# A change to a kernel

A Trainium2 kernel in raw Bass. Each change is traced through the code before it is run; then its result is given, and at the end why.

## The inputs

From the reference program:

~~~python
D_MODEL = 1024
BATCH = 1
SEQ = 2048
DEPTH = 1
CHUNK = 64
N_META = 16
Q_BLOCK = 128
MIX_WIDTH = D_MODEL
EPS = 1e-6
NEG = -1e30
DA_HEADS = 4
DA_WIDTH = MIX_WIDTH // 2
DA_V_DIM = DA_WIDTH // DA_HEADS
DA_HEAD_DIM = DA_V_DIM // 2
DA_QK = DA_HEADS * 2 * DA_HEAD_DIM
MLA_HEADS = 4
MLA_WIDTH = MIX_WIDTH - DA_WIDTH
MLA_V = MLA_WIDTH // MLA_HEADS
MLA_NOPE = 128
MLA_ROPE = 64
MLA_Q_RANK = D_MODEL // 4
MLA_KV_RANK = D_MODEL // 8
ROPE_THETA = 10000.0
IN_SIZES = (DA_QK, DA_QK, DA_WIDTH, MLA_Q_RANK, MLA_KV_RANK, MLA_ROPE)
IN_WIDTH = sum(IN_SIZES)
IN_SPLITS = tuple(int(s) for s in np.cumsum(IN_SIZES)[:-1])
D_FF = 4 * D_MODEL
kernel_name = "hymba_diffattn_mla_sandwich_block"
_drawn_inputs = setup_inputs
def setup_inputs(seed: int = 0) -> dict:
    key = jax.random.key(seed)
    ks = jax.random.split(key, 24)
    f32 = jnp.float32
    def nrm(k, shape, scale):
        return jax.random.normal(k, shape, f32) * scale
    def gain(k, shape):
        return 1.0 + 0.02 * jax.random.normal(k, shape, f32)
    return {
        "x": nrm(ks[0], (BATCH, SEQ, D_MODEL), 1.0),
        "meta_tokens": nrm(ks[1], (N_META, D_MODEL), 1.0),
        "g_attn_pre": gain(ks[2], (DEPTH, D_MODEL)),
        "w_in": nrm(ks[3], (DEPTH, D_MODEL, IN_WIDTH), D_MODEL ** -0.5),
        "da_lambda_q1": nrm(ks[4], (DEPTH, DA_HEAD_DIM), 0.1),
        "da_lambda_k1": nrm(ks[5], (DEPTH, DA_HEAD_DIM), 0.1),
        "da_lambda_q2": nrm(ks[6], (DEPTH, DA_HEAD_DIM), 0.1),
        "da_lambda_k2": nrm(ks[7], (DEPTH, DA_HEAD_DIM), 0.1),
        "g_da_sub": gain(ks[8], (DEPTH, DA_V_DIM)),
        "g_mla_q": gain(ks[9], (DEPTH, MLA_Q_RANK)),
        "w_mla_q_up": nrm(ks[10], (DEPTH, MLA_Q_RANK, MLA_HEADS * (MLA_NOPE + MLA_ROPE)), MLA_Q_RANK ** -0.5),
        "g_mla_kv": gain(ks[11], (DEPTH, MLA_KV_RANK)),
        "w_mla_kv_up": nrm(ks[12], (DEPTH, MLA_KV_RANK, MLA_HEADS * (MLA_NOPE + MLA_V)), MLA_KV_RANK ** -0.5),
        "w_o": nrm(ks[13], (DEPTH, MIX_WIDTH, D_MODEL), MIX_WIDTH ** -0.5),
        "g_attn_post": gain(ks[14], (DEPTH, D_MODEL)),
        "g_mlp_pre": gain(ks[15], (DEPTH, D_MODEL)),
        "w_ff1": nrm(ks[16], (DEPTH, D_MODEL, D_FF), D_MODEL ** -0.5),
        "w_ff2": nrm(ks[17], (DEPTH, D_FF, D_MODEL), D_FF ** -0.5),
        "g_mlp_post": gain(ks[18], (DEPTH, D_MODEL)),
    }
def setup_inputs(seed=0):
    import zlib
    import numpy as np
    out = dict(_drawn_inputs(seed))
    spreads = {}
    factors = {'g_da_sub': 26.389,
     'g_mla_q': 8.0,
     'g_mla_kv': 8.0,
     'g_attn_post': 10.396,
     'g_mlp_pre': 38.593,
     'g_mlp_post': 62.882,
     'da_lambda_k1': 4.626,
     'da_lambda_q2': 4.882}
    for name, (base, spread) in spreads.items():
        noise = np.random.default_rng([zlib.crc32(name.encode()), seed]).standard_normal(out[name].shape)
        drawn = base * np.exp(spread * noise) if base else spread * noise
        out[name] = __import__('jax').numpy.asarray(drawn.astype(out[name].dtype))
    for name, factor in factors.items():
        out[name] = (out[name] * factor).astype(out[name].dtype)
    return out
~~~

## The kernel

This version passes the check below. Parts that the changes do not touch are left out, as marked.

~~~python
import math
from contextlib import ExitStack
import numpy as np
import concourse.bass as bass
from concourse import mybir
F32 = mybir.dt.float32
F32R = mybir.dt.float32r
ALU = mybir.AluOpType
ACT = mybir.ActivationFunctionType
AX = mybir.AxisListType
P = 128
D = 1024
SEQ = 2048
META = 16
L = SEQ + META
CHUNK = 64
NT = SEQ // P
KD = D // P
# ... lines 19 to 21 left out
DA_H, DA_HD, DA_V = 4, 64, 128
MLA_H, NOPE, ROPE, MLA_V = 4, 128, 64, 128
QR, KVR = 256, 128
# ... lines 25 to 32 left out
LP = 2176
U0 = LP - L
R0, RP = 16, 2080
EVEN_CHUNKS = [(0, META + 3 * P)] + [(META + P * t, P * n) for t, n in ((3, 4), (7, 3), (10, 3), (13, 3))]
TILES = [(0, META)] + [(META + P * i, P) for i in range(NT)]
ds = bass.ds
def f32(ap):
    return ap.bitcast(F32)
def hold(engine, sem, value):
    engine.wait_ge(sem, value)
    engine.nop(nofuse=True)
def flat(ap):
    return ap.rearrange("a p n -> p (a n)")
def aligned(nc, ctx, name, shape, dt=F32, side="left"):
    n = math.prod(shape[1:])
    tile = ctx.enter_context(nc.sbuf_tensor(name, [shape[0], n + -n % (P if n >= P else 32)], dt, side=side))[:, 0:n]
    names = ["a", "b", "c", "d"][:len(shape) - 1]
    return tile if len(names) == 1 else tile.rearrange(f"p ({' '.join(names)}) -> p {' '.join(names)}", **dict(zip(names, shape[1:])))
class Memory:
    def __init__(self, nc, ctx, used):
        self.nc, self.ctx, self.used, self.sems = nc, ctx, used, []
# ... lines 54 to 56 left out
    def sb(self, name, shape, dt=F32):
        return aligned(self.nc, self.ctx, name, shape, dt)
    def ps(self, name, cols=512):
        return self.ctx.enter_context(self.nc.psum_tensor(name, [P, cols], F32))
    def sem(self, name):
        self.sems.append(self.nc.alloc_semaphore(name))
        return self.sems[-1]
# ... lines 64 to 69 left out
class Projection:
    def __init__(self, mem):
        self.w_hi, self.w_lo = (mem.sb(f"w_{s}", [P, 2, KD * P], F32R) for s in ("hi", "lo"))
        self.o_hi, self.o_lo = (mem.sb(f"o_{s}", [P, L], F32R) for s in ("hi", "lo"))
        self.stored = [mem.sem(f"qk_stored{q}") for q in range(len(EVEN_CHUNKS))]
        self.w_hi_ready, self.w_lo_ready = mem.sem("cv_w_hi_ready"), mem.sem("cv_w_lo_ready")
    def wait_stored(self, engine):
        for sem in self.stored:
            engine.wait_ge(sem, 32 * 2 * DA_W // P)
def in_proj(nc, io, scr, u_hi, u_lo, ident, g_col, eps, cv_w, up, shared):
# ... lines 80 to 83 left out
    w_hi, w_lo, o_hi, o_lo, stored = shared.w_hi, shared.w_lo, shared.o_hi, shared.o_lo, shared.stored
    with ExitStack() as ctx:
        mem = Memory(nc, ctx, io.used)
# ... lines 87 to 114 left out
        with nc.Block() as block:
            @block.sync
            def _(sp):
                def load(n):
# ... lines 119 to 121 left out
                    sp.dma_start(xt[0:rows, n % NX, :], io.meta if n == 0 else io.x[0, r0 - META:r0 - META + rows, :]).then_inc(x_loaded[n % NX], 16)
                def load_w(m, u):
                    sp.dma_start(w_raw[:, u], w_v[:, :, ds(m * P, P)]).then_inc(w_loaded[u], 16)
                def store(m):
                    for q, (c0, n) in enumerate(EVEN_CHUNKS):
                        sp.wait_ge(lo_ready, NQ * m + q + 1)
                        for src, dst in ((o_hi, scr.qk_hi), (o_lo, scr.qk_lo)):
                            sp.dma_start(flat(dst[ds(m, 1), :, c0:c0 + n]), f32(src[:, c0:c0 + n])).then_inc(stored[q], 16)
                def store_early(i):
                    m, c0, n, slot, o0 = early_place(i)
                    sp.wait_ge(lo_ready, i + 1)
                    for src, dst in ((o_hi, scr.qk_hi), (o_lo, scr.qk_lo)):
                        sp.dma_start(dst[m, :, c0:c0 + n], f32(src[:, o0:o0 + n])).then_inc(stored[slot], 16)
                load(0)
                load(1)
                sp.dma_start(ident[:, :], io.ident).then_inc(const_loaded, 16)
                sp.dma_start(g_col[:, :], io.g_attn_pre).then_inc(const_loaded, 16)
# ... lines 139 to 144 left out
                for i in range(len(EARLY)):
# ... lines 146 to 152 left out
                    if i == 5:
                        sp.wait_ge(xn_ready, NT + 1)
                        for at, c0, n in CV_COLS[0]:
                            sp.dma_start(cv_w[:, :, at:at + n], w_v[:, :, c0:c0 + n]).then_inc(cv_loaded, 16)
# ... lines 157 to 165 left out
            def _(pool):
# ... lines 167 to 169 left out
                pool.memset(eps[:, :], EPS).then_inc(eps_ready, 1)
# ... lines 171 to 179 left out
                pool.tensor_tensor(cv_w[:, :, :], cv_w[:, :, :], g_col[:, :].unsqueeze(2).broadcast_to([P, KD, CV_W]), ALU.mult).then_inc(cv_gained, 1)
            @block.scalar
            def _(act):
                def stats(n):
# ... lines 184 to 188 left out
                    act.activation(std[0:rows, v:v + 1], ssq[0:rows, v:v + 1], ACT.Sqrt,
                                   bias=eps[0:rows, :], scale=1.0 / D).then_inc(std_ready, 1)
                def high_of(n):
                    c0, rows = TILES[n]
                    act.wait_ge(xT_ready, n + 1)
                    act.activation(u_hi[:, :, c0:c0 + rows], turned(n % 2, rows), ACT.Copy).then_inc(uhi_ready, 1)
                def split(m, u):
# ... lines 196 to 198 left out
                    act.activation(weights(w_hi, u), w_raw[:, u], ACT.Copy).then_inc(w_hi_ready, 1)
                def early_high(i):
                    m, c0, n, slot, o0 = early_place(i)
                    act.wait_ge(sums_ready, i + 1)
                    if slot in SLOT[:i]:
                        act.wait_ge(stored[slot], 32)
                    act.activation(o_hi[:, o0:o0 + n], ps[i % 4][:, 0:n], ACT.Copy).then_inc(hi_ready, 1)
                def high(m):
                    for q, (c0, n) in enumerate(EVEN_CHUNKS):
                        act.wait_ge(sums_ready, NQ * m + q + 1)
                        act.wait_ge(stored[q], 32 * m)
# ... lines 210 to 236 left out
                act.activation(quarter_of([w_hi], 0), cv_w[:, 0:KD // 4], ACT.Copy).then_inc(shared.w_hi_ready, 1)
                high(NM - 1)
            @block.vector
            def _(dve):
# ... lines 241 to 254 left out
                def split(m, u):
                    dve.wait_ge(w_hi_ready, m + 1)
                    dve.tensor_tensor(weights(w_lo, u), w_raw[:, u], f32(weights(w_hi, u)), ALU.subtract).then_inc(w_lo_ready, 1)
# ... lines 258 to 288 left out
                dve.wait_ge(shared.w_hi_ready, 1)
                dve.tensor_tensor(quarter_of([w_lo], 0), cv_w[:, 0:KD // 4], f32(quarter_of([w_hi], 0)), ALU.subtract).then_inc(shared.w_lo_ready, 1)
# ... lines 291 to 323 left out
                    if i >= 4:
                        pe.wait_ge(lo_ready, i - 3)
                    sums(ps[i % 4], m, *EVEN_CHUNKS[q])
                    for n in range(AHEAD + STEP * i, AHEAD + STEP * (i + 1)):
                        if n <= NT:
                            turn(n)
                product(2, 0)
                product(3, 1)
                with pe.Fori(1, NM // 2 - 1) as j:
                    product(2 * j + 2, 0)
                    product(2 * j + 3, 1)
def quarter_of(w, q):
    return w[q // 2][:, q % 2].rearrange("p (k n) -> p k n", k=KD // 4)
# ... lines 337 to 343 stand in the diff
        mem = Memory(nc, ctx, io.used)
        w_hi = [shared.w_hi, mem.sb("cv_w_hi", [P, 2, KD * P], F32R)]
        w_lo = [shared.w_lo, mem.sb("cv_w_lo", [P, 2, KD * P], F32R)]
        trig, tmp = (mem.sb(f"cv_{s}", [P, 2, 2, ROPE]) for s in ("trig", "tmp"))
        cn, o_hi = f32(shared.o_hi[:, 0:2 * W]).rearrange("p (u n) -> p u n", u=2), shared.o_hi[:, 2 * W:4 * W].rearrange("p (u n) -> p u n", u=2)
        o_lo, v_out = shared.o_lo[:, 0:2 * W].rearrange("p (u n) -> p u n", u=2), f32(shared.o_lo[:, 2 * W:4 * W]).rearrange("p (u n) -> p u n", u=2)
        ssq = mem.sb("cv_ssq", [P, 2, 2])
        std = mem.sb("cv_std", [P, 2, 2])
        rstd = mem.sb("cv_rstd", [P, 2, 2])
        junk = v_out[:, 0, 0:QR]
        v_copied = mem.sem("cv_v_copied")
        v_stored = [mem.sem(f"cv_v_stored{u}") for u in range(2)]
# ... lines 356 to 358 left out
        w_hi_ready, w_lo_ready = shared.w_hi_ready, shared.w_lo_ready
        trig_loaded = [mem.sem(f"cv_trig_loaded{u}") for u in range(2)]
        sums_ready, ssq_ready, root_ready, rstd_ready = (mem.sem(f"cv_{s}_ready") for s in ("sums", "ssq", "root", "rstd"))
        rot_ready, cn_ready, cT_ready = (mem.sem(f"cv_{s}_ready") for s in ("rot", "cn", "cT"))
        latent_stored = [mem.sem(f"cv_latent_stored{u}") for u in range(2)]
        hi_ready, lo_ready = mem.sem("cv_hi_ready"), mem.sem("cv_lo_ready")
        w_read = mem.sem("cv_w_read")
        stored = [mem.sem(f"cv_stored{u}") for u in range(2)]
        N = len(TILES)
        KP = KD // NP
        with nc.Block() as block:
            @block.sync
            def _(sp):
                def load_trig(n):
# ... lines 373 to 375 left out
                    sp.dma_start(trig[0:rows, n % 2], io.trig_tm[r0:r0 + rows]).then_inc(trig_loaded[n % 2], 16)
# ... lines 377 to 379 left out
                for at, c0, n in CV_COLS[1]:
                    sp.dma_start(cv_w[:, :, at:at + n], w_in_rows(io)[:, :, c0:c0 + n]).then_inc(w_loaded, 16)
                for n, (r0, rows) in enumerate(TILES):
                    sp.wait_ge(cn_ready, n + 1)
                    sp.dma_start(scr.latent[r0:r0 + rows, :], cn[0:rows, n % 2, QR:QR + KVR]).then_inc(latent_stored[n % 2], 16)
                    sp.wait_ge(lo_ready, n + 1)
                    for src, dst in ((o_hi, scr.c_hi), (o_lo, scr.c_lo)):
                        sp.dma_start(dst[:, :, r0:r0 + rows], f32(src[:, n % 2]).rearrange("p (f t) -> p f t", f=4)[:, :, 0:rows]).then_inc(stored[n % 2], 16)
                    if n + 2 < N:
                        load_trig(n + 2)
                for n, (r0, rows) in enumerate(TILES):
                    if n % 2 and n // 2 <= QR // P:
# ... lines 392 to 401 stand in the diff
                pool.wait_ge(w_loaded, 16 * len(CV_COLS[1]))
                pool.tensor_tensor(cv_w[:, :, :], cv_w[:, :, :], g_col[:, :].unsqueeze(2).broadcast_to([P, KD, W]), ALU.mult).then_inc(w_gained, 1)
                pool.wait_ge(up.q_loaded, 16 * UP_Q_LOADS)
                for k in range(QR // P):
                    pool.tensor_scalar(up.q_raw[:, k], up.q_raw[:, k], up.g_q[:, k:k + 1], 1.0, ALU.mult, ALU.mult).then_inc(up.gained, 1)
                pool.wait_ge(up.kv_loaded, 16 * 3)
                for part in range(2):
                    pool.tensor_scalar(up.kv_raw[:, part], up.kv_raw[:, part], up.g_kv[:, :], 1.0, ALU.mult, ALU.mult).then_inc(up.gained, 1)
            @block.scalar
            def _(act):
                def split(g):
                    if g >= NP:
# ... lines 414 to 416 left out
                        else:
                            act.wait_ge(sums_ready, N)
                    q = g % NP
                    act.activation(quarter_of(w_hi, q), cv_w[:, q * KP:(q + 1) * KP], ACT.Copy).then_inc(w_hi_ready, 1)
                def stats(n):
# ... lines 422 to 431 left out
                    act.activation(std[0:rows, n % 2, 1:2], ssq[0:rows, n % 2, 1:2], ACT.Sqrt,
                                   bias=eps[0:rows, :], scale=1.0 / KVR).then_inc(root_ready, 1)
                def high(n):
                    rows = TILES[n][1]
                    act.wait_ge(cT_ready, n + 1)
                    if n >= 2:
                        act.wait_ge(stored[n % 2], 32 * (n // 2))
# ... lines 439 to 443 left out
                shared.wait_stored(act)
# ... lines 445 to 454 left out
                for n in range(N):
                    m, rows = N + n, TILES[n][1]
                    act.wait_ge(sums_ready, m + 1)
                    if n >= 2:
                        act.wait_ge(v_stored[n % 2], 16 * (n // 2))
                    act.activation(v_out[0:rows, n % 2], ps[m % 2][0:rows, :], ACT.Copy).then_inc(v_copied, 1)
            @block.vector
            def _(dve):
# ... lines 463 to 467 left out
                def normalise(n):
                    u, rows = n % 2, TILES[n][1]
                    kr, swapped = QR + KVR, QR + KVR + ROPE
                    dve.wait_ge(trig_loaded[u], 16 * (n // 2) + 16)
                    dve.wait_ge(ssq_ready, 2 * n + 2)
                    dve.tensor_tensor(tmp[0:rows, u, 0], ps[u][0:rows, kr:kr + ROPE], trig[0:rows, u, 0], ALU.mult).then_inc(rot_ready, 1)
# ... lines 474 to 478 left out
                    if n >= 2:
                        dve.wait_ge(cT_ready, n - 1)
                        dve.wait_ge(latent_stored[u], 16 * (n // 2))
# ... lines 482 to 495 left out
                shared.wait_stored(dve)
# ... lines 497 to 507 left out
            def _(pe):
                def product(m):
                    c0, rows = TILES[m % N]
                    if m >= N + 2:
                        pe.wait_ge(v_copied, m - 1 - N)
                    elif m >= 2:
                        pe.wait_ge(cn_ready, m - 1)
                    for k in range(KD):
                        if m % N == 0 and k % KP == 0:
                            pe.wait_ge(w_lo_ready, NP * (m // N) + k // KP + 1)
# ... lines 518 to 520 left out
                        if m == N - 1 and k % KP == KP - 1 and k < KD - 1:
                            t.then_inc(w_read, 1)
                    t.then_inc(sums_ready, 1)
                def turn(n):
# ... lines 525 to 527 left out
                        pe.wait_ge(lo_ready, n - 1)
                    for f in range(4):
                        t = pe.transpose(pt[n % 2][:, f * P:f * P + rows], cn[0:rows, n % 2, f * P:(f + 1) * P],
                                         ident[0:rows, 0:rows])
                    t.then_inc(cT_ready, 1)
                for n in range(N):
                    product(n)
                    if n:
                        turn(n - 1)
                product(N)
                turn(N - 1)
                for n in range(1, N):
                    product(N + n)
# ... lines 541 to 554 stand in the diff
    HALF = ROPE // 2
    if at < QR // P:
        k = at
        src = io.w_q_up[0, k * P:(k + 1) * P, :].rearrange("p (h n) -> p h n", h=MLA_H)
        to = up.q_raw[:, k]
        swapped = to[:, NQF + NR:WQ].rearrange("p (h n) -> p h n", h=MLA_H)
        for dst, part in ((to[:, 0:NQF].rearrange("p (h n) -> p h n", h=MLA_H), src[:, :, 0:NOPE]),
                          (to[:, NQF:NQF + NR].rearrange("p (h n) -> p h n", h=MLA_H), src[:, :, NOPE:NOPE + ROPE]),
                          (swapped[:, :, 0:HALF], src[:, :, NOPE + HALF:NOPE + ROPE]),
                          (swapped[:, :, HALF:ROPE], src[:, :, NOPE:NOPE + HALF])):
            sp.dma_start(dst, part).then_inc(up.q_loaded, 16)
    if at == QR // P:
        sp.dma_start(up.g_q[:, :], io.g_mla_q).then_inc(up.q_loaded, 16)
        src = io.w_kv_up[0].rearrange("p (h n) -> p h n", h=MLA_H)
        for part in range(2):
            sp.dma_start(up.kv_raw[:, part].rearrange("p (h n) -> p h n", h=MLA_H),
                         src[:, :, part * NOPE:part * NOPE + P]).then_inc(up.kv_loaded, 16)
        sp.dma_start(up.g_kv[:, :], io.g_mla_kv).then_inc(up.kv_loaded, 16)
def mla_up(nc, io, scr, ident, up, ahead, shared):
    KQ = QR // P
    NPC = SEQ // 512
    with ExitStack() as ctx:
# ... lines 577 to 599 stand in the diff
        stored = ahead.up_stored
        TURN_K, TURN_V = 0, 1 + KQ
        to_turn = [kv_raw[:, 0]] + [q_raw[:, k, 0:NQF] for k in range(KQ)] + [kv_raw[:, 1]]
        jobs = [("turn", n) for n in (1, 2, TURN_K)]
        for piece in range(NPC):
            jobs += [("rope", piece, p) for p in range(NR // P)]
            if piece == 0:
                jobs += [("fold", k) for k in range(KQ)]
            jobs += [("q", piece, h) for h in range(MLA_H)]
            if piece == 0:
                jobs += [("turn", TURN_V)]
            if piece in (1, 2):
# ... lines 612 to 627 left out
        def cols(piece):
            return slice(512 * piece, 512 * piece + 512)
        def folded(i):
            kind, n = jobs[i]
            if kind == "turn":
                return turned_hi[:, n], turned_lo[:, n]
            return w_hi[:, n, 0:NQF], w_lo[:, n, 0:NQF]
        def before(last):
            return max((i for i, b in enumerate(first_banks) for w in range(2 if jobs[i][0] == "rope" else 1)
                        if b + w <= last - NB), default=None)
        def slot(engine, i):
            if outs[i] >= NS:
                engine.wait_ge(stored[outs[i] % NS], 16 * (outs[i] // NS))
            return out[:, outs[i] % NS]
# ... lines 642 to 670 stand in the diff
                    else:
                        dst = (scr.mqr if kind == "rope" else scr.mq)[b, :, cols(a)]
                    sp.dma_start(dst, out[:, outs[i] % NS]).then_inc(stored[outs[i] % NS], 16)
                ahead.up_stores = [len(stores[u::NS]) for u in range(NS)]
            @block.gpsimd
            def _(pool):
                for r, i in enumerate(ropes):
                    dst = slot(pool, i)
                    pool.wait_ge(rot_ready, 2 * r + 2)
                    pool.tensor_tensor(dst, rot[:, r % 2, 0], rot[:, r % 2, 1], ALU.add).then_inc(taken["pool"], 1)
            @block.scalar
            def _(act):
                act.wait_ge(up.gained, KQ)
                act.activation(w_hi[:, :, NQF:WQ], q_raw[:, :, NQF:WQ], ACT.Copy).then_inc(rope_w_hi, 1)
                for i, (kind, *_) in enumerate(jobs):
                    if i in WO_AT:
# ... lines 687 to 691 left out
                        act.activation(wo_hi[:, :, :], wo_raw[:, part], ACT.Copy).then_inc(wo_hi_ready, 1)
# ... lines 693 to 695 left out
                    elif takers[i] == "act":
                        dst = slot(act, i)
                        act.wait_ge(sums_ready, i + 1)
                        act.activation(dst, at(i)[:, :], ACT.Copy).then_inc(taken["act"], 1)
            @block.vector
            def _(dve):
                dve.wait_ge(rope_w_hi, 1)
                dve.tensor_tensor(w_lo[:, :, NQF:WQ], q_raw[:, :, NQF:WQ], f32(w_hi[:, :, NQF:WQ]), ALU.subtract).then_inc(rope_w_lo, 1)
                for i, (kind, *args) in enumerate(jobs):
                    if i in WO_AT:
                        dve.wait_ge(wo_hi_ready, WO_AT[i] + 1)
                        dve.tensor_tensor(wo_lo[:, :, :], wo_raw[:, WO_AT[i]], f32(wo_hi[:, :, :]), ALU.subtract).then_inc(wo_lo_ready, 1)
# ... lines 708 to 711 left out
                    elif kind == "rope":
                        r = ropes.index(i)
                        dve.wait_ge(trig_loaded[args[0]], 16)
# ... lines 715 to 717 left out
                        for part in range(2):
                            dve.tensor_tensor(rot[:, r % 2, part], ps[(first_banks[i] + part) % NB][:, :],
                                              trig[:, part, cols(args[0])], ALU.mult).then_inc(rot_ready, 1)
                    elif takers[i] == "dve":
                        dst = slot(dve, i)
                        dve.wait_ge(sums_ready, i + 1)
                        dve.tensor_copy(dst, at(i)[:, :]).then_inc(taken["dve"], 1)
            @block.tensor
            def _(pe):
# ... lines 727 to 733 left out
                for i, (kind, *args) in enumerate(jobs):
# ... lines 735 to 739 left out
                    if kind == "turn":
                        n = args[0]
                        pe.wait_ge(up.gained, {TURN_K: KQ + 1, TURN_V: KQ + 2}.get(n, n))
# ... lines 743 to 751 left out
                    elif kind == "vo":
# ... lines 753 to 756 left out
                        v = tuple(t[:, TURN_V, h * P:(h + 1) * P] for t in (turned_hi, turned_lo))
                        m = three(at(i)[:, :], [(v, (wo_hi[:, h % 2, cols(half)], wo_lo[:, h % 2, cols(half)]))])
                    else:
                        piece, n = args
                        if kind == "rope" and n == 0:
                            pe.wait_ge(c_loaded[piece], 32)
                        if args == [0, 0]:
                            if kind == "rope":
                                pe.wait_ge(rope_w_lo, 1)
                            else:
                                made(("fold", KQ - 1))
                        for part in range(2 if kind == "rope" else 1):
                            w0 = n * P if kind == "q" else NQF + part * NR + n * P
                            m = three(ps[(first_banks[i] + part) % NB][:, :],
                                      [((w_hi[:, k, w0:w0 + P], w_lo[:, k, w0:w0 + P]), (c_hi[:, k, cols(piece)], c_lo[:, k, cols(piece)]))
                                       for k in range(KQ)])
                    m.then_inc(sums_ready, 1)
UP_OUTS = 8
def row_chunks(i):
    width = META + P * (i + 1)
    n = -(-width // 512)
    step = -(-width // n // 32) * 32
# ... lines 779 to 784 stand in the diff
    ahead.keys = wide[:, :, 0:L]
    ahead.bias = sb("bias", [P, L], F32)
    ahead.q = sb("q", [P, 2, 2, 512], F32R)
    ahead.lam = sb("lam", [P, 4, DA_HD], F32)
    ahead.lam_loaded = mem.sem("ahead_lam_loaded")
    ahead.start_loaded = [mem.sem(f"ahead_start_loaded{g}") for g in range(NT // 4)]
    ahead.q_loaded = [mem.sem(f"ahead_q_loaded{u}") for u in range(2)]
    ahead.up_stored = [mem.sem(f"ahead_up_stored{u}") for u in range(UP_OUTS)]
    ahead.o_stored = [mem.sem(f"ahead_o_stored{u}") for u in range(2)]
    ahead.latent_loaded = mem.sem("ahead_latent_loaded")
    ahead.latent_q_loaded = [mem.sem(f"ahead_latent_q_loaded{u}") for u in range(2)]
    return ahead
def by_component(src, h, cols):
    return src[ds(h, 1), :, cols].rearrange("a (c p) n -> p (a c) n", c=2)
def load_q(sp, scr, ahead, h, g):
# ... lines 800 to 814 stand in the diff
    sp.dma_start(q_raw[:, 0], flat(scr.mq[ds(h, 1), :, cols])).then_inc(ahead.latent_q_loaded[g % 2], 16)
    for half in range(2):
        sp.dma_start(q_raw[64 * half:64 * half + 64, 1],
                     flat(scr.mqr[ds(pair, 1), u * 64:u * 64 + 64, cols])).then_inc(ahead.latent_q_loaded[g % 2], 16)
class LatentStart:
    def __init__(self, nc, mem, ctx, da_ctx):
        right = lambda ctx, name, shape, dt=F32: aligned(nc, ctx, name, shape, dt, side="right")
        self.o_out = right(ctx, "o_out", [P, 2, 512])
        with ExitStack() as place:
            self.second = right(place, "da_second", [P, 2, L])
        self.qs = right(ctx, "ml_qs", [P, 2, 3, 512], F32R)
        right(da_ctx, "da_second_rest", [P, 2 * L + -2 * L % P - 6 * 512])
        self.q_hi_ready, self.q_split = mem.sem("ml_q_hi_ready"), mem.sem("ml_q_split")
def attention(nc, io, scr, ident, ahead, latent):
# ... lines 829 to 832 left out
    with ExitStack() as ctx:
        mem = Memory(nc, ctx, io.used)
        keys = (ahead.keys, mem.sb("da_keys", [P, 4, LP], F32R)[:, :, 0:L])
# ... lines 836 to 844 left out
        mx = mem.sb("da_mx", [P, 2, COMPS, 5])
# ... lines 846 to 970 left out
        with nc.Block() as block:
            @block.sync
            def _(sp):
                def load_keys(h, u):
                    for j, src in enumerate((scr.qk_hi, scr.qk_lo)):
                        for half in range(2):
                            sp.dma_start(f32(keys[u][half * 64:half * 64 + 64, j::2, :]),
                                         by_component(src, h + DA_H, slice(0, L))).then_inc(keys_loaded[u], 16)
                def load_bias(h, u):
                    sp.dma_start(bias[u][:, :], flat(io.bias[ds(h, 1), :, :])).then_inc(bias_loaded[u], 16)
                def load_latent():
                    for j, src in enumerate((scr.c_hi, scr.c_lo)):
                        sp.dma_start(f32(ahead.keys[:, 2 * j:2 * j + 2, :]), src[:, 2:4, :]).then_inc(ahead.latent_loaded, 16)
                    sp.dma_start(ahead.bias[:, :], io.bias[DA_H, :, :]).then_inc(ahead.latent_loaded, 16)
                def load_v(h, g):
                    cols = ds(h * P, P)
                    sp.dma_start(v[:, 4 * g:4 * g + 4, :],
                                 scr.v[META + 512 * g:META + 512 * g + 512, cols].rearrange("(t p) n -> p t n", p=P)).then_inc(v_loaded[g], 16)
                    if g == 0:
                        sp.dma_start(v_meta[:, :], scr.v[0:META, cols]).then_inc(v_loaded[g], 16)
# ... lines 991 to 1183 left out
class MixStart:
    W_AHEAD, W_IN_WALK = 4, 2
    def __init__(self, nc, mem, ctx, wide, latent):
        right = lambda name, shape, dt=F32: aligned(nc, ctx, name, shape, dt, side="right")
# ... lines 1188 to 1193 left out
        self.w_hi, self.w_lo = ([wide[:, k, D * i:D * i + D] for k in range(self.W_AHEAD)] for i in range(2))
# ... lines 1195 to 1206 left out
def latent_attention(nc, io, scr, ident, work, ahead, mix):
# ... lines 1208 to 1210 left out
    with ExitStack() as ctx:
        mem = Memory(nc, ctx, io.used)
# ... lines 1213 to 1223 left out
        eps = mem.sb("ml_eps", [P, 1])
# ... lines 1225 to 1338 left out
        with nc.Block() as block:
            @block.sync
            def _(sp):
                def load_q(h, pair, u, g):
                    load_latent_q(sp, scr, ahead, h, pair, u, g)
# ... lines 1344 to 1364 left out
                for g in range(NG):
                    sp.dma_start(v_raw[:, 4 * g:4 * g + 4, :],
                                 scr.latent[META + 512 * g:META + 512 * g + 512, :].rearrange("(t p) n -> p t n", p=P)).then_inc(v_loaded[g], 16)
                    if g == 0:
                        sp.dma_start(v_raw[0:META, NT, :], scr.latent[0:META, :]).then_inc(v_loaded[g], 16)
# ... lines 1370 to 1387 left out
            def _(pool):
# ... lines 1389 to 1393 left out
                pool.memset(eps[:, :], EPS).then_inc(const_set, 1)
# ... lines 1395 to 1401 left out
            def _(act):
# ... lines 1403 to 1421 left out
                def split_v(h, g, **at):
                    if first_head(h):
                        act.wait_ge(v_loaded[g], 32 if g == 0 else 16)
                        act.activation(v_hi[:, 4 * g:4 * g + 4], v_raw[:, 4 * g:4 * g + 4], ACT.Copy).then_inc(v_hi_ready, 1)
                        if g == 0:
                            act.activation(v_hi[0:META, NT], v_raw[0:META, NT], ACT.Copy).then_inc(v_hi_ready, 1)
# ... lines 1428 to 1438 left out
                def split_w(k):
                    act.wait_ge(mix.w_gained, k + 1)
                    act.activation(mix.w_hi[k], work[:, k], ACT.Copy).then_inc(mix.w_hi_ready, 1)
                def last_high(h, g, t, **at):
# ... lines 1443 to 1448 left out
                    if t == 6:
                        act.wait_ge(mix.mean_ready, 1)
                        act.activation(y_rstd, ps_s[0][:, :], ACT.Ln, bias=eps[:, :]).then_inc(mix.log_ready, 1)
# ... lines 1452 to 1462 left out
            def _(dve):
# ... lines 1464 to 1494 left out
                def split_v(h, g, **at):
                    if first_head(h):
# ... lines 1497 to 1499 left out
                        if g == 0:
                            dve.tensor_tensor(v_lo[0:META, NT], v_raw[0:META, NT], f32(v_hi[0:META, NT]), ALU.subtract).then_inc(v_split, 1)
# ... lines 1502 to 1511 left out
                def split_w(k):
                    dve.wait_ge(mix.w_hi_ready, k + 1)
                    dve.tensor_tensor(mix.w_lo[k], work[:, k], f32(mix.w_hi[k]), ALU.subtract).then_inc(mix.w_lo_ready, 1)
# ... lines 1515 to 1529 left out
            def _(pe):
                def scores(h, n, pair, u):
# ... lines 1532 to 1539 left out
                    cols = slice(P * b, P * b + P)
# ... lines 1541 to 1585 left out
PIECES = ("c11", "c12", "c21", "c22")
# ... lines 1587 to 1592 left out
        c0 = 1024 * g + 512 * cols
# ... lines 1594 to 1630 left out
    for i, place in enumerate(((0, 0), (0, 1), (1, 1))):
# ... lines 1632 to 1667 left out
def load_stationary(sp, io, scr, raw, n):
    u, g = n % 2, group_of(n)
    at = n - first_of(g)
    for r in range(2):
        if g < FF1_GROUPS:
            c0 = (2 * at + r) * P
            src = io.w_ff1.rearrange("a (k p) n -> p (a k) n", p=P)[:, :, c0:c0 + P]
        else:
            m0 = KD * (g - FF1_GROUPS)
            src = scr.hid[2 * at + r, :, m0:m0 + KD, :]
        sp.dma_start(raw.tile[:, u, r], src).then_inc(raw.loaded[u], 16)
# ... lines 1679 to 1686 left out
    def wait_stored(self, engine, *which):
        for sems in which:
            for sem in sems:
                engine.wait_ge(sem, 16 * NT // 2)
def mix_out(nc, io, scr, work, ident, ring, raw, early, mix):
    with ExitStack() as ctx:
        mem = Memory(nc, ctx, io.used)
        xres, hn = work[:, 0:2], work[:, 2:4]
        w_hi, w_lo = (had + [rest[:, k] for k in range(KD - len(had))] for had, rest in
# ... lines 1696 to 1703 left out
        eps = mem.sb("mo_eps", [P, 1])
# ... lines 1705 to 1728 left out
        with nc.Block() as block:
            @block.sync
            def _(sp):
# ... lines 1732 to 1736 left out
                sp.dma_start(g_post[:, :], io.g_attn_post.broadcast_to([P, D])).then_inc(const_loaded, 16)
# ... lines 1738 to 1740 left out
                for sem in mix.o_stored:
                    sp.wait_ge(sem, 16 * 2 * MLA_H)
# ... lines 1743 to 1747 left out
                def body(s, u, nth, prep, post, first):
# ... lines 1749 to 1755 left out
                    cols = ds((s - 2) * P, P)
                    hold(sp, h_ready, s - 1)
                    sp.dma_start(io.out[0, cols, :], h[:, u]).then_inc(h_stored[u], 16)
# ... lines 1759 to 1777 left out
            def _(pool):
                pool.memset(ones[:, :], 1.0 / DA_V).then_inc(const_set, 1)
                pool.memset(eps[:, :], EPS).then_inc(const_set, 1)
# ... lines 1781 to 1790 left out
            def _(act):
                act.wait_ge(const_set, 2)
                def split_w(k):
                    if k >= 4:
                        act.wait_ge(w_loaded[k % 4], 16)
                    act.activation(w_hi[k], work[:, k % 4], ACT.Copy).then_inc(w_hi_ready, 1)
                def rstd(src, s, u, at):
                    n = 6 * (s - 2) + at
                    act.activation(hn[:, u], src, ACT.Square, accum_out=stat[:, u, at:at + 1]).then_inc(stat_step, 1)
                    act.wait_ge(stat_step, n + 1)
                    act.activation(stat[:, u, at + 1:at + 2], stat[:, u, at:at + 1], ACT.Ln, bias=eps[:, :], scale=1.0 / D).then_inc(stat_step, 1)
                    act.wait_ge(stat_step, n + 2)
                    act.activation(stat[:, u, at + 2:at + 3], stat[:, u, at + 1:at + 2], ACT.Exp, scale=-0.5).then_inc(stat_step, 1)
                def body(s, u, nth, prep, post, first):
# ... lines 1805 to 1818 left out
                    if prep:
                        act.wait_ge(mean_ready, s + 1)
                        act.activation(y_rstd[:, :], ps_r[:, :], ACT.Ln, bias=eps[:, :]).then_inc(y_log_ready, 1)
# ... lines 1822 to 1830 left out
            def _(dve):
                def split_w(k):
                    dve.wait_ge(w_hi_ready, k + 1)
                    dve.tensor_tensor(w_lo[k], work[:, k % 4], f32(w_hi[k]), ALU.subtract).then_inc(w_lo_ready, 1)
# ... lines 1835 to 1872 left out
            def _(pe):
                pe.wait_ge(const_set, 2)
                def product(s, u, half):
                    cols = slice(512 * half, 512 * half + 512)
# ... lines 1877 to 1903 left out
def mlp(nc, io, scr, ring, raw, early, wide):
# ... lines 1905 to 1907 left out
    with ExitStack() as ctx:
        mem = Memory(nc, ctx, io.used)
# ... lines 1910 to 1916 left out
        eps = mem.sb("ff_eps", [P, 1])
# ... lines 1918 to 1931 left out
        last_total, last_put, last_stored = (mem.sem(f"ff_last_{s}") for s in ("total", "put", "stored"))
        hid_ready = mem.sem("ff_hid_ready")
        stored, added, totalled, out_added = ({s: [mem.sem(f"ff_{what}_{s}_{u}") for u in range(2)] for s in PIECES}
# ... lines 1935 to 1964 left out
        def piece_free(engine, name, n):
# ... lines 1966 to 1968 left out
            elif last < PLAIN:
                engine.wait_ge(stored[name][u], nth(last))
# ... lines 1971 to 1985 left out
        with nc.Block() as block:
            @block.sync
            def _(sp):
                def store(name, n):
                    if n < NFF1:
# ... lines 1991 to 1994 left out
                        sp.dma_start(scr.hid[t:t + 4, :, m, :].rearrange("t p c -> p t c"),
                                     piece[name][n % 2].rearrange("p (t c) -> p t c", t=4)).then_inc(stored[name][n % 2], 16)
                    elif n < PLAIN:
                        made(sp, name, n)
                        sp.dma_start(piece_place(scr.acc, name, n), piece[name][n % 2]).then_inc(stored[name][n % 2], 16)
                def load_raw(n):
                    sp.wait_ge(st_lo_ready, split_count("p4", n - 2))
                    g, at = group_of(n), n - first_of(group_of(n))
                    if g >= FF1_GROUPS:
                        used = first_of(at // 4) + 4 * (g - FF1_GROUPS) + 3
                        for name in PIECES:
                            for v in range(2):
                                sp.wait_ge(stored[name][v], nth(used - (used - v) % 2))
# ... lines 2008 to 2024 left out
                def middle(n):
# ... lines 2026 to 2039 left out
                    if n == SUMMED + 1:
                        sp.wait_ge(mv_lo_ready, all_made)
                        sp.dma_start(g_post, io.g_mlp_post.broadcast_to([P, D]).rearrange("p (h n) -> p h n", h=2)).then_inc(gain_loaded, 16)
# ... lines 2043 to 2073 left out
            def _(pool):
                def add_up(name, n):
                    u = n % 2
                    if n < SUMMED:
                        made(pool, name, n)
                        if n < PLAIN + GROUPS[FF1_GROUPS + 1]:
                            pool.wait_ge(stored[name][u], nth(n - GROUPS[FF1_GROUPS]))
# ... lines 2081 to 2091 left out
                pool.memset(eps[:, :], EPS).then_inc(eps_set, 1)
# ... lines 2093 to 2102 left out
            def _(act):
# ... lines 2104 to 2142 left out
                def rstd(n, r0, r1):
# ... lines 2144 to 2147 left out
                    act.activation(stat[:, u, 1, r0:r1], stat[:, u, 0, r0:r1], ACT.Ln, bias=eps[:, :], scale=1.0 / D).then_inc(log_ready, 1)
# ... lines 2149 to 2351 left out
SCRATCH = {
    "qk_hi": (8, P, L), "qk_lo": (8, P, L),
    "c_hi": (P, 4, L), "c_lo": (P, 4, L),
    "v": (L, DA_W), "latent": (L, KVR),
    "mq": (MLA_H, P, SEQ), "mqr": (2, P, SEQ),
    "w_vo": (MLA_H, KVR, D),
    "yT": (8, P, SEQ),
    "u": (P, KD, SEQ), "t": (6, 4, P, KD // 2, 512), "hid": (NT, P, DFF // P, P),
    "acc": (SEQ, D),
}
def build(nc, ins, out):
    io, scr = Arrays(), Arrays()
    (io.x, io.meta, io.g_attn_pre, io.w_in, io.lam_q1, io.lam_k1, io.lam_q2, io.lam_k2, io.g_da_sub, io.g_mla_q,
     io.w_q_up, io.g_mla_kv, io.w_kv_up, io.w_o, io.g_attn_post, io.g_mlp_pre, io.w_ff1, io.w_ff2, io.g_mlp_post,
     io.ident, io.trig_tm, io.trig_fm, io.bias) = ins
    io.out, io.used = out, []
    (scr.qk_hi, scr.qk_lo, scr.c_hi, scr.c_lo, scr.v, scr.latent, scr.mq, scr.mqr, scr.w_vo, scr.yT, scr.u, scr.t, scr.hid,
     scr.acc) = (nc.dram_tensor(f"scr_{n}", s, F32).ap() for n, s in SCRATCH.items())
# ... lines 2370 to 2390 stand in the diff
            with ExitStack() as da_ctx:
                latent = LatentStart(nc, mix_mem, mix_ctx, da_ctx)
                attention(nc, io, scr, ident, ahead, latent)
            clear_used(nc, io.used)
            work = aligned(nc, mix_ctx, "work", [P, DA_H, D], side="right")
            mix = MixStart(nc, mix_mem, mix_ctx, wide, latent)
            latent_attention(nc, io, scr, ident, work, ahead, mix)
            ahead_ctx.close()
            ring, raw, early = Ring(nc, mem), stationary_tiles(nc, mem), First(nc, mem)
            mix_out(nc, io, scr, work, ident, ring, raw, early, mix)
        mlp(nc, io, scr, ring, raw, early, wide)
    clear_used(nc, io.used)
def constants():
    inv_freq = (1.0 / (np.float32(10000.0) ** (np.arange(0, ROPE, 2, dtype=np.float32) / np.float32(ROPE)))).astype(np.float32)
    ang = np.arange(L, dtype=np.float32)[:, None] * inv_freq[None, :]
    cos, sin = np.cos(ang).astype(np.float32), np.sin(ang).astype(np.float32)
    trig_tm = np.stack([np.concatenate([cos, cos], 1), np.concatenate([-sin, sin], 1)], 1)
    trig_fm = np.ascontiguousarray(np.tile(trig_tm[META:].transpose(2, 1, 0), (2, 1, 1)))
    p, c = np.arange(P)[:, None], np.arange(L)[None, :]
    dist = np.abs(META + p + (NT - 1) * P - c).astype(np.float32)
    seen = (p >= CHUNK) | (c < (NT - 1) * P + META + CHUNK)
# ... lines 2412 to 2436 left out
~~~

## The check

Each version is built for the chip and then run in the instruction-level simulator with its race detector on. The run must end, and the outputs must be finite and agree with the reference within bounds. A version can fail by a data race, a semaphore race, a deadlock, NaN or inf, wrong values, a read of memory that it has not written, or a refusal by the build. The simulator fills memory that was never written with NaN and refuses most reads of bytes that still belong to an earlier tile. The race detector takes semaphore waits and drains, with what follows from them, as order. Queue order serves between TensorE's matmuls and transposes, except in the row-tile case below; on another engine it does not order a compute instruction's write after an earlier compute instruction's read, whatever the distance. It also counts as data races, when nothing orders them, two engines on one PSUM bank and 32-partition quadrant, reads included; two matmuls from different row tiles of one tiling mode into one bank and quadrant; and two Pool instructions in which different Q7 cores both read or both write the same 16 partitions, the cores being counted from each operand's start partition. A wait on an engine's compute instruction covers its earlier compute instructions. Most reads of SBUF or PSUM bytes last written under another tensor's name are refused, padding included.

## Change 1, to the kernel above

~~~diff
--- before.py
+++ after.py
@@ -337,7 +337,7 @@
 CV_W = 512
 CV_COLS = [[(0, C_Q, QR + KVR + ROPE), (QR + KVR + ROPE, C_R + ROPE // 2, ROPE // 2), (QR + KVR + ROPE + ROPE // 2, C_R, ROPE // 2)],
            [(0, 2 * DA_W, DA_W)]]
-def cv_proj(nc, io, scr, u_hi, u_lo, ident, g_col, eps, cv_w, up, shared):
+def cv_proj(nc, io, scr, u_hi, u_lo, ident, g_col, eps, cv_w, up, shared, ahead):
     W = CV_W
     NP = 4
     with ExitStack() as ctx:
@@ -392,10 +392,18 @@
                         load_up_weights(sp, io, up, n // 2)
                     sp.wait_ge(v_copied, n + 1)
                     sp.dma_start(scr.v[r0:r0 + rows, :], v_out[0:rows, n % 2]).then_inc(v_stored[n % 2], 16)
-                shared.wait_stored(sp)
-                for u in range(2):
-                    sp.wait_ge(stored[u], 32 * len(range(u, N, 2)))
-                    sp.wait_ge(latent_stored[u], 16 * len(range(u, N, 2)))
+                    if n == 4:
+                        for u in range(2):
+                            sp.wait_ge(stored[u], 32 * len(range(u, N, 2)))
+                            sp.wait_ge(latent_stored[u], 16 * len(range(u, N, 2)))
+                        shared.wait_stored(sp)
+                    if n >= 4 and n % 4 == 0:
+                        load_latent_piece(sp, scr, up, n // 4 - 1)
+                    if n >= 5 and n % 4 == 1:
+                        load_trig_piece(sp, io, up, n // 4 - 1)
+                    if n in (6, 10):
+                        load_first_keys(sp, scr, ahead, n // 4 - 1)
+                load_trig_piece(sp, io, up, NT // 4 - 1)
                 shared.v_stored = [(v_stored[u], 16 * len(range(u, N, 2))) for u in range(2)]
             @block.gpsimd
             def _(pool):
@@ -541,14 +549,28 @@
 NQF, NR = MLA_H * NOPE, MLA_H * ROPE
 WQ = NQF + 2 * NR
 UP_Q_LOADS = 4 * (QR // P) + 1
-def up_weights(nc, mem, ctx):
+def pieces_place(nc, mem, ctx, up):
+    aligned(nc, ctx, "up_filler", [P, 8 * LP - 4 * LP - AHEAD_WORDS])
+    tokens = slice(U0 + META, U0 + META + SEQ)
+    c = aligned(nc, ctx, "up_c", [P, 2 * (QR // P), LP], F32R)[:, :, tokens]
+    up.c_hi, up.c_lo = c[:, 0:QR // P], c[:, QR // P:2 * (QR // P)]
+    up.trig = aligned(nc, ctx, "up_trig", [P, 2, LP])[:, :, tokens]
+    up.c_loaded = [mem.sem(f"up_c_loaded{q}") for q in range(NT // 4)]
+    up.trig_loaded = [mem.sem(f"up_trig_loaded{q}") for q in range(NT // 4)]
+def load_latent_piece(sp, scr, up, q):
+    for src, dst in ((scr.c_hi, up.c_hi), (scr.c_lo, up.c_lo)):
+        sp.dma_start(f32(dst[:, :, 512 * q:512 * q + 512]), src[:, 0:QR // P, META + 512 * q:META + 512 * q + 512]).then_inc(up.c_loaded[q], 16)
+def load_trig_piece(sp, io, up, q):
+    cols = slice(512 * q, 512 * q + 512)
+    sp.dma_start(up.trig[:, :, cols], io.trig_fm[:, :, cols]).then_inc(up.trig_loaded[q], 16)
+def up_weights(nc, mem, ctx, edge):
     up = Arrays()
     sb = lambda name, shape: aligned(nc, ctx, f"up_{name}", shape, side="right")
     up.space = sb("space", [P, KD, CV_W])
     words = up.space[:, :, :].rearrange("p k n -> p (k n)")
     up.q_raw = words[:, 0:QR // P * WQ].rearrange("p (k n) -> p k n", n=WQ)
     up.kv_raw = words[:, QR // P * WQ:QR // P * WQ + 2 * MLA_H * P].rearrange("p (u n) -> p u n", u=2)
-    up.g_q, up.g_kv = sb("g_q", [P, QR // P]), sb("g_kv", [P, 1])
+    up.g_q, up.g_kv = edge[:, 0:QR // P], edge[:, QR // P:QR // P + 1]
     up.q_loaded, up.kv_loaded, up.gained = (mem.sem(f"up_{s}") for s in ("q_loaded", "kv_loaded", "gained"))
     return up
 def load_up_weights(sp, io, up, at):
@@ -577,23 +599,21 @@
         mem = Memory(nc, ctx, io.used)
         NS = UP_OUTS
         out = mem.sb("mu_out", [P, NS, 512])
-        c_hi = mem.sb("mu_c_hi", [P, KQ, SEQ], F32R)
-        c_lo = mem.sb("mu_c_lo", [P, KQ, SEQ], F32R)
+        mem.sb("mu_c_place", [P, (2 * KQ + 2) * LP + 4 * LP - AHEAD_WORDS - NS * 512])
+        c_hi, c_lo, trig = up.c_hi, up.c_lo, up.trig
         kv_raw, q_raw = up.kv_raw, up.q_raw
-        wo_raw = mem.sb("mu_wo_raw", [P, 2, 2, D])
+        w_hi = mem.sb("mu_w_hi", [P, KQ, WQ], F32R)
+        w_lo = mem.sb("mu_w_lo", [P, KQ, WQ], F32R)
+        turned_hi = mem.sb("mu_turned_hi", [P, 2 + KQ, MLA_H * P], F32R)
+        turned_lo = mem.sb("mu_turned_lo", [P, 2 + KQ, MLA_H * P], F32R)
         wo_hi = mem.sb("mu_wo_hi", [P, 2, D], F32R)
         wo_lo = mem.sb("mu_wo_lo", [P, 2, D], F32R)
-        turned_hi = mem.sb("mu_turned_hi", [P, 2 + KQ, MLA_H * P], F32R)
-        turned_lo = mem.sb("mu_turned_lo", [P, 2 + KQ, MLA_H * P], F32R)
-        w_hi = mem.sb("mu_w_hi", [P, KQ, WQ], F32R)
-        w_lo = mem.sb("mu_w_lo", [P, KQ, WQ], F32R)
-        trig = mem.sb("mu_trig", [P, 2, SEQ])
+        wo_raw = mem.sb("mu_wo_raw", [P, 2, 2, D])
         rot = mem.sb("mu_rot", [P, 2, 2, 512])
         NB = 8
         ps = [mem.ps(f"mu_ps{i}") for i in range(NB)]
         wo_loaded = [mem.sem(f"mu_wo_loaded{part}") for part in range(2)]
-        c_loaded = [mem.sem(f"mu_c_loaded{q}") for q in range(NPC)]
-        trig_loaded = [mem.sem(f"mu_trig_loaded{q}") for q in range(NPC)]
+        c_loaded, trig_loaded = up.c_loaded, up.trig_loaded
         rope_w_hi, rope_w_lo, wo_hi_ready, wo_lo_ready = (mem.sem(f"mu_{s}") for s in ("rope_w_hi", "rope_w_lo", "wo_hi", "wo_lo"))
         sums_ready, rot_ready, fold_hi_ready = (mem.sem(f"mu_{s}_ready") for s in ("sums", "rot", "fold_hi"))
         taken = {who: mem.sem(f"mu_taken_by_{who}") for who in ("act", "dve", "pool")}
@@ -642,29 +662,23 @@
         with nc.Block() as block:
             @block.sync
             def _(sp):
-                def load_piece(q):
-                    for src, dst in ((scr.c_hi, c_hi), (scr.c_lo, c_lo)):
-                        sp.dma_start(f32(dst[:, :, cols(q)]), src[:, 0:KQ, META + 512 * q:META + 512 * q + 512]).then_inc(c_loaded[q], 16)
-                    if q == 0:
-                        for sem, value in shared.v_stored:
-                            sp.wait_ge(sem, value)
-                    sp.dma_start(trig[:, :, cols(q)], io.trig_fm[:, :, cols(q)]).then_inc(trig_loaded[q], 16)
                 def load_wo(part):
                     rows = DA_W + 2 * P * part
                     sp.dma_start(wo_raw[:, part], io.w_o[0, rows:rows + 2 * P, :].rearrange("(h p) n -> p h n", p=P)).then_inc(wo_loaded[part], 16)
-                load_piece(0)
-                load_piece(1)
+                for sem, value in shared.v_stored:
+                    sp.wait_ge(sem, value)
                 load_wo(0)
-                for q in range(2, NPC):
-                    load_piece(q)
+                load_first_rest(sp, io, scr, ahead, 0)
                 load_wo(1)
-                load_first_head(sp, io, scr, ahead, 0)
                 for j, src in enumerate((io.lam_q1, io.lam_k1, io.lam_q2, io.lam_k2)):
                     sp.dma_start(ahead.lam[:, j], src.broadcast_to([P, DA_HD])).then_inc(ahead.lam_loaded, 16)
                 for i in stores:
                     kind, a, b = jobs[i]
                     if kind == "rope" and b == 0 and a >= 2:
-                        load_first_head(sp, io, scr, ahead, a - 1)
+                        if a == 2:
+                            load_first_rest(sp, io, scr, ahead, 1)
+                        else:
+                            load_first_head(sp, io, scr, ahead, a - 1)
                     sp.wait_ge(taken[takers[i]], taken_by[i])
                     if kind == "vo":
                         dst = scr.w_vo[a, :, cols(b)]
@@ -779,6 +793,7 @@
     return [(c, min(step, width - c)) for c in range(0, width, step)]
 GROUP0_W = META + 512
 KEY_PIECES = [(0, GROUP0_W)] + [(GROUP0_W + 512 * q, 512) for q in range(NT // 4 - 1)]
+AHEAD_WORDS = LP + 4 * 512 + 4 * DA_HD
 def tiles_ahead(nc, mem, ctx, wide):
     ahead = Arrays()
     sb = lambda name, shape, dt: aligned(nc, ctx, f"ahead_{name}", shape, dt)
@@ -800,15 +815,21 @@
     for j, src in enumerate((scr.qk_hi, scr.qk_lo)):
         sp.dma_start(f32(ahead.q[64 * j:64 * j + 64, g % 2]),
                      by_component(src, h, slice(META + 512 * g, META + 512 * g + 512))).then_inc(ahead.q_loaded[g % 2], 16)
-def load_first_head(sp, io, scr, ahead, g):
+def load_first_keys(sp, scr, ahead, g):
     c0, n = KEY_PIECES[g]
-    cols, back_cols = slice(c0, c0 + n), slice(L - c0 - n, L - c0)
-    if g < 2:
-        load_q(sp, scr, ahead, 0, g)
+    cols = slice(c0, c0 + n)
     for j, src in enumerate((scr.qk_hi, scr.qk_lo)):
         for half in range(2):
             sp.dma_start(f32(ahead.keys[half * 64:half * 64 + 64, j::2, cols]),
                          by_component(src, DA_H, cols)).then_inc(ahead.start_loaded[g], 16)
+def load_first_head(sp, io, scr, ahead, g):
+    load_first_keys(sp, scr, ahead, g)
+    load_first_rest(sp, io, scr, ahead, g)
+def load_first_rest(sp, io, scr, ahead, g):
+    c0, n = KEY_PIECES[g]
+    back_cols = slice(L - c0 - n, L - c0)
+    if g < 2:
+        load_q(sp, scr, ahead, 0, g)
     sp.dma_start(ahead.bias[:, back_cols], io.bias[0, :, back_cols]).then_inc(ahead.start_loaded[g], 16)
 def load_latent_q(sp, scr, ahead, h, pair, u, g):
     cols, q_raw = slice(512 * g, 512 * g + 512), f32(ahead.q[:, g % 2])
@@ -2370,21 +2391,25 @@
     with ExitStack() as ctx:
         mem = Memory(nc, ctx, io.used)
         ident = mem.sb("ident", [P, P])
-        ctx.enter_context(nc.sbuf_tensor("right_edge", [P, 88], F32, side="right"))
+        edge = ctx.enter_context(nc.sbuf_tensor("right_edge", [P, 88], F32, side="right"))
         ahead_ctx = ctx.enter_context(ExitStack())
         with ExitStack() as up_ctx:
-            up = up_weights(nc, mem, up_ctx)
+            up = up_weights(nc, mem, up_ctx, edge)
             with ExitStack() as in_ctx:
                 early = Memory(nc, in_ctx, io.used)
+                with ExitStack() as place:
+                    wide = aligned(nc, place, "wide", [P, 4, LP], F32R)
+                    ahead = tiles_ahead(nc, mem, place, wide)
+                    pieces_place(nc, mem, place, up)
                 u_hi, u_lo = (early.sb(f"u_{s}", [P, KD, LP], F32R)[:, :, U0:LP] for s in ("hi", "lo"))
                 g_eps = early.sb("g_eps", [P, P])
                 g_col, eps = g_eps[:, 0:KD], g_eps[:, KD:KD + 1]
                 cv_w = up.space
                 shared = Projection(early)
                 in_proj(nc, io, scr, u_hi, u_lo, ident, g_col, eps, cv_w, up, shared)
-                cv_proj(nc, io, scr, u_hi, u_lo, ident, g_col, eps, cv_w, up, shared)
-            wide = mem.sb("wide", [P, 4, LP], F32R)
-            ahead = tiles_ahead(nc, mem, ahead_ctx, wide)
+                cv_proj(nc, io, scr, u_hi, u_lo, ident, g_col, eps, cv_w, up, shared, ahead)
+            mem.sb("wide_place", [P, 4 * LP])
+            aligned(nc, ahead_ctx, "ahead_place", [P, AHEAD_WORDS])
             mla_up(nc, io, scr, ident, up, ahead, shared)
         with ExitStack() as mix_ctx:
             mix_mem = Memory(nc, mix_ctx, io.used)
~~~

### Trace

1. The diff, in order.
 - `cv_proj` takes `ahead`.
 - SP's v loop: the `stored`, `latent_stored` and `wait_stored` waits move to n == 4. Loads of c, trig and first-head key pieces are added inside the loop, and one last trig load after it.
 - `pieces_place` makes handles `up_c` and `up_trig` and 8 semaphores. `g_q` and `g_kv` move into `right_edge`.
 - `mla_up`: c and trig come from `up`, a spacer `mu_c_place` is added, and the other tiles are reordered. `load_piece` is removed, and the `v_stored` wait now precedes `load_wo(0)`.
 - `load_first_head` is split into keys and rest.
 - `build`: `wide` and `ahead` are placed before `u_hi`. Spacers `wide_place` and `ahead_place` hold the same space later.

2. Addresses, in words after `ident` (base B). L = 2064, LP = 2176, U0 = 112.
 - `u_hi` is 0..17408 and `u_lo` is 17408..34816.
 - `wide` is 0..8704. `bias` pads 2064 to 2176, `q` is 2048 and `lam` is 256, together 4480 = `AHEAD_WORDS`, so `ahead` is 8704..13184.
 - The filler is 8704 - 4480 = 4224, ending at 17408.
 - `up_c` is 17408..26112 and `up_trig` is 26112..30464.
 - So `wide` lies on planes 0..3 of `u_hi`, `up_c` on planes 0..3 of `u_lo`, and `up_trig` on planes 4 and 5 of `u_lo`, all with the same pitch.

3. Does a c or trig load overwrite `u_lo` columns that a product still needs? `tokens` starts at U0 + META, so piece q covers tokens 16+512q..528+512q, tiles 4q+1..4q+4.
 - First trip: n = 4 loads q = 0 (tiles 1..4) after `sp.wait_ge(v_copied, n + 1)`, value 5. ACT makes the fifth increment after `sums_ready` N+5, which is `product(N + 4)`. PE's earlier matmuls are covered with it.
 - Middle: n = 8 loads q = 1, tiles 5..8. Last: n = 16 loads q = 3, tiles 13..16; N = 17, so n = 16 exists.
 - Trig: n = 5, 9, 13 load q = 0, 1, 2, and the line after the loop loads q = 3 once v_copied is 17.
 Every overwritten column has had its last product.

4. The keys start at physical column 0, not U0; does that shift break the count? n = 6 gives g = 0, columns 0..528, tokens up to 416; tiles 0..6 reach token 784. n = 10 gives g = 1, columns 528..1040, tokens 416..928; tiles 0..10 reach 1296. The shift only makes the load safer. Later products read columns never written under the name `wide`, so no foreign-name read arises.

5. Are the DRAM sources complete? c loads read `scr.c_hi` and `scr.c_lo`. At n == 4 SP waits `stored[u]` for 32·9 and 32·8, the full counts, and the n == 4 load is placed after that block. The keys at n = 6 follow `shared.wait_stored(sp)`. `scr.latent` keeps its wait too. Could these waits hang? All stores of that kind were issued before the v loop, and nothing they need comes from v loop trips 5 onward. `load_up_weights` at n = 5 merely comes later. No cycle.

6. Semaphore totals. `c_loaded[q]` gets two DMAs, 32, and PE waits 32. `trig_loaded[q]` gets 16, and DVE waits 16. `start_loaded[g]` gets four key DMAs and one bias DMA, as the former body gave. Group 1 has its keys at n = 10 and its rest at rope piece 2; piece 3 still calls `load_first_head` with 2. No group is loaded twice or dropped among 0..2. The wait lines in `attention` are left out, but the totals match the former ones.

7. Layout in `mla_up`. `wide_place` and `ahead_place` end at 13184. `mu_out` is 4096, to 17280. `mu_c_place` is 13056 + 8704 - 4480 - 4096 = 13184, ending at 30464, the end of `up_trig`. Then:
 - `w_hi` to 32512, `w_lo` to 34560
 - `turned_hi` to 36608, `turned_lo` to 38656
 - `wo_hi` to 40704, `wo_lo` to 42752
 - `wo_raw` to 46848, `rot` to 48896
 No writer in `mla_up` touches `up_c`, `up_trig` or the loaded keys. The bias, q and lam loads, into 8704..13184, now come in `mla_up`, after the last products of the earlier block.

8. Do the still unfinished v stores collide with new tiles? `g_eps` ends at 34944, the shared `w_hi` and `w_lo` at 39040, and `o_hi` at 41216, so `o_lo` is 41216..43392 and `v_out` is 42240..43264. It overlaps `wo_lo` and `wo_raw`. SP waits `shared.v_stored` before `load_wo(0)`, so `wo_raw` is safe. `wo_lo` is written by DVE only after `wo_hi_ready`, which rests on the `wo_raw` load. `w_hi`, `turned_*` and `rot` lie clear of it. The c and latent stores from `o_hi` and `o_lo` were waited for at n == 4. The overlap is closed by waits.

9. Space, in bytes. Left: 128 + 48896 = 49024 words. Right: 88 + 4096 = 4184. The sum is 53208 words, 212832 bytes. The Trainium skill's SBUF page gives 224 KiB less 16 KiB of DMA scratch, 212992 bytes, so at most 160 bytes remain. With the former `g_q` and `g_kv` tiles, 64 words more, it would be 213088 and not fit; the move into `right_edge` makes the difference. A further small builder reservation is possible. The 88-word edge puts the right tiles on a 128-word boundary if the end is at 53208 words, since 53208 - 88 = 415·128; that would be an exact fit, with left and right meeting at 49024.

10. `right_edge` as operand: `up.g_q` is columns 0..2 and `up.g_kv` is column 2. Both are loaded under that name at n = 5 and read by Pool after `q_loaded` 16·9 and `kv_loaded` 48. No other printed line writes the edge. The [P, 1] fp32 pointer scalars remain legal in SBUF.

11. Names and lifetime. `up_c` and `up_trig` are written and read through the same handles. `wide` keeps one handle for every reader, while the spacers are never written or read. Using a handle after its placing context closes has the same shape as `da_second` in `LatentStart`. The c handles stay F32R and the DMA uses `f32(...)`; trig stays F32.

12. Semaphore supply: 8 piece semaphores now live until the end, and the `ahead` ones start earlier. `clear_used` is printed only after `attention`, up to which all of them were held anyway, so that peak does not grow. Later phases hold 8 more; their full number is left out.

13. Weighing: no printed line leaves an access unordered. The riskiest new access is the c load into `u_lo` at n = 4q+4, closed by `sp.wait_ge(v_copied, n + 1)`. The remaining doubt is the SBUF fit, within 160 bytes, which the sum allows. The forecast is a pass.

Verdict before the run: it passes the check (chance of passing: 86 in 100).

### Result

The version passed the check. It also gave the right result on a Trainium2 chip.

## Why change 1 passed

A near version failed with a data race:

~~~text
RaceCondition: Single-core race (core 0)
WRITE(da_mx) without proper synchronization with prior op READ(mu_out) that updates ahead_up_stored4 to 64, but this WRITE only waited on ahead_up_stored4 >= 48. The prior op is SDMA packets on HWDGE queue of SP (qSPDynamicHW) engines 0,1,2,3,4,5,6,7,8,9,10,11,12,13,14,15 (#273 on engine 0).
Prior Instruction I-3562 :  SP DMACopy wait:S[mu_taken_by_act]>=11 out=[dt.float32@scr_mq_set+1536:[[2048, 128], [1, 512]]] in=[dt.float32@mu_out_set+2048:[[4096, 128], [1, 512]]] queue=qSPDynamicHW mode=Copy oob_is_err=True cce_op=AluOpType.bypass single_packet=False ant_dge_precooked=True  update:S[ahead_up_stored4]+=16
[cut]
~~~

From that version to this one (the hunks that bear on the fault; 3 others are left out):

~~~diff
--- before.py
+++ after.py
@@ -551,5 +551,5 @@
 UP_Q_LOADS = 4 * (QR // P) + 1
 def pieces_place(nc, mem, ctx, up):
-    aligned(nc, ctx, "up_filler", [P, 7 * LP - 4 * LP - AHEAD_WORDS])
+    aligned(nc, ctx, "up_filler", [P, 8 * LP - 4 * LP - AHEAD_WORDS])
     tokens = slice(U0 + META, U0 + META + SEQ)
     c = aligned(nc, ctx, "up_c", [P, 2 * (QR // P), LP], F32R)[:, :, tokens]
@@ -599,16 +599,16 @@
         mem = Memory(nc, ctx, io.used)
         NS = UP_OUTS
-        rot = mem.sb("mu_rot", [P, 2, 2, 512])
-        mem.sb("mu_c_place", [P, (2 * KQ + 2) * LP])
+        out = mem.sb("mu_out", [P, NS, 512])
+        mem.sb("mu_c_place", [P, (2 * KQ + 2) * LP + 4 * LP - AHEAD_WORDS - NS * 512])
         c_hi, c_lo, trig = up.c_hi, up.c_lo, up.trig
         kv_raw, q_raw = up.kv_raw, up.q_raw
+        w_hi = mem.sb("mu_w_hi", [P, KQ, WQ], F32R)
+        w_lo = mem.sb("mu_w_lo", [P, KQ, WQ], F32R)
         turned_hi = mem.sb("mu_turned_hi", [P, 2 + KQ, MLA_H * P], F32R)
         turned_lo = mem.sb("mu_turned_lo", [P, 2 + KQ, MLA_H * P], F32R)
-        w_hi = mem.sb("mu_w_hi", [P, KQ, WQ], F32R)
-        w_lo = mem.sb("mu_w_lo", [P, KQ, WQ], F32R)
         wo_hi = mem.sb("mu_wo_hi", [P, 2, D], F32R)
         wo_lo = mem.sb("mu_wo_lo", [P, 2, D], F32R)
         wo_raw = mem.sb("mu_wo_raw", [P, 2, 2, D])
-        out = mem.sb("mu_out", [P, NS, 512])
+        rot = mem.sb("mu_rot", [P, 2, 2, 512])
         NB = 8
         ps = [mem.ps(f"mu_ps{i}") for i in range(NB)]
~~~

The easiest place to break was the end of `mla_up`, where stores out of `mu_out` are still in flight when `attention` reuses the space. `out = mem.sb("mu_out", [P, NS, 512])` stays the first tile there, at words 13184 to 17280 after `ident`, as before the change. The first tile that `attention` allocates is `da_keys`, at 13184 to 21888, so it covers all of `mu_out`. The wait that orders its first writes after the stores is left out; `ahead.up_stores` likely supplies the counts.

The near version allocated `mu_out` last, at 44672 to 48768. There `da_mx`, a tile of statistics, fell on it. The message shows the fourth store from slot 4 (`mu_out_set+2048`, the semaphore `ahead_up_stored4` going to 64) against a write that had waited only for 48. That is likely the wait in `slot` before the slot's fourth filling, which covers three stores. The rule comes from the message: a wait that stops short of a DMA's full completion count does not order a write after that DMA's read.

To keep `mu_out` first, the filler grew from `7 * LP` to `8 * LP`, which moves `up_c` from 15232 to 17408, beyond the end of `mu_out`. The spacer `mu_c_place` subtracts `NS * 512` to match.

The trace in hindsight. The forecast was right, but its reasons are incomplete. Steps 3 to 5 decide the early loads, with correct counts. Step 7's addresses recount correctly, but it tests only writers inside `mla_up`. No step asks which `attention` tile falls on `mu_out` while its last stores drain, which is the near version's fault. The result settles step 9's fit (53208 words, 212832 bytes) and step 12's semaphore supply. Step 8's order for `wo_lo` and step 6's totals in `attention` rest partly on left-out lines.

To carry over. When tiles are reordered in a phase that ends with DMA stores in flight, compute which tiles of the next phase fall on the store source, and check that each first writer there waits for the last store's full count, itself or through an engine that has waited for it, not just the count used for slot reuse.
